# A change to a kernel

A Trainium2 kernel in Tile. Each change is traced through the code before it is run; then its result is given, and at the end why.

## The inputs

From the reference program:

~~~python
D_MODEL = 2048
BATCH = 1
SEQ = 512
DEPTH = 1
CHUNK = 64
MEM_TOKENS = 256
NORM_EPS = 1e-6
GDN_HEAD_DIM = 128
GDN_WIDTH = D_MODEL // 2
GDN_HEADS = GDN_WIDTH // GDN_HEAD_DIM
GDN_CONV = 4
GDN_COLS = 4 * GDN_WIDTH + 2 * GDN_HEADS
RWKV_HEAD_DIM = 64
RWKV_WIDTH = D_MODEL - GDN_WIDTH
RWKV_HEADS = RWKV_WIDTH // RWKV_HEAD_DIM
RWKV_DECAY_RANK = 64
RWKV_AAA_RANK = 64
RWKV_GATE_RANK = 160
RWKV_GN_EPS = 64e-5
RWKV_COLS = 3 * RWKV_WIDTH + RWKV_DECAY_RANK + RWKV_AAA_RANK + RWKV_GATE_RANK
IN_PROJ_COLS = GDN_COLS + RWKV_COLS
XA_HEADS = 4
XA_HEAD_DIM = D_MODEL // XA_HEADS
D_FF = 4 * D_MODEL
kernel_name = "hybrid_gdn_rwkv7_xattn_block"
~~~

The reference program's inputs, by name, type and shape:

~~~text
x: float32 [1, 512, 2048]
mem: float32 [1, 256, 2048]
norm_mix: float32 [1, 2048]
w_in: float32 [1, 2048, 7472]
gdn_conv_w: float32 [1, 4, 3072]
gdn_A_log: float32 [1, 8]
gdn_dt_bias: float32 [1, 8]
gdn_norm_w: float32 [1, 128]
rwkv_mu: float32 [1, 3360]
rwkv_w0: float32 [1, 1024]
rwkv_w2: float32 [1, 64, 1024]
rwkv_a0: float32 [1, 1024]
rwkv_a2: float32 [1, 64, 1024]
rwkv_g2: float32 [1, 160, 1024]
rwkv_k_k: float32 [1, 1024]
rwkv_k_a: float32 [1, 1024]
rwkv_r_k: float32 [1, 16, 64]
rwkv_ln_w: float32 [1, 1024]
rwkv_ln_b: float32 [1, 1024]
w_out: float32 [1, 2048, 2048]
norm_xattn: float32 [1, 2048]
norm_mem: float32 [1, 2048]
xattn_wq: float32 [1, 2048, 2048]
xattn_wk: float32 [1, 2048, 2048]
xattn_wv: float32 [1, 2048, 2048]
xattn_wo: float32 [1, 2048, 2048]
norm_mlp: float32 [1, 2048]
mlp_w_up: float32 [1, 2048, 8192]
mlp_w_down: float32 [1, 8192, 2048]
norm_final: float32 [2048]
~~~

## The kernel

This version passes the check below. Parts that the changes do not touch are left out, as marked.

~~~python
import math
from contextlib import ExitStack
import numpy as np
import concourse.bass as bass
import concourse.tile as tile
from concourse import mybir
F32 = mybir.dt.float32
F32R = mybir.dt.float32r
AF = mybir.ActivationFunctionType
ALU = mybir.AluOpType
AX = mybir.AxisListType
PSUM = bass.MemoryType.PSUM
DRAM = bass.MemoryType.DRAM
P = 128
# ... lines 15 to 22 left out
for _n, _w in (("ident", 128), ("ones", 128), ("mA", 128),
               ("lv64", 2 * 64), ("cen", 64), ("sneg", 128), ("mbias", 128),
# ... lines 25 to 37 left out
def constants():
# ... lines 39 to 43 left out
    put("ident", np.eye(P))
# ... lines 45 to 54 left out
    put("cen", np.tile(np.eye(64) - 1.0 / 64, (2, 1)))
# ... lines 56 to 59 left out
def build(tc, I, out):
    nc = tc.nc
    V, S, GP, PE = nc.vector, nc.scalar, nc.gpsimd, nc.tensor
# ... lines 63 to 68 left out
    pq_cm = tc.tile_pool(name="pq", bufs=1)
    pq = pq_cm.__enter__()
# ... lines 71 to 74 left out
    cst = pq.tile([P, NCST - NC0], F32, name="cst")
# ... lines 76 to 84 left out
    ident, ones = K("ident"), K("ones")
# ... lines 86 to 93 left out
    def psb(nm, tag="mx", bufs=2):
        return tile_of(ps, [P, 512], F32, tag, nm, bufs)
    def mm(o, l, r, start=True, stop=True):
        PE.matmul(o, l, r, start=start, stop=stop)
# ... lines 98 to 100 left out
    def split(src, hi, lo, gain=None):
        if gain is None:
            S.copy(hi, src)
# ... lines 104 to 117 left out
    def wload(src):
        raw = wraw()
        nc.sync.dma_start(raw if len(src.shape) == 2 else raw.rearrange("p (a b) -> p a b", b=P), src)
# ... lines 121 to 123 left out
    def gemm(pt, wsrc, nk, hi, lo):
        for h in range(nk // 8):
            wh, wl = wload(wsrc[:, h * 1024:(h + 1) * 1024] if nk > 8 else wsrc)
            for kk in range(8):
                k = h * 8 + kk
                sl = slice(kk * P, (kk + 1) * P)
# ... lines 130 to 134 left out
    state = {"table": "", "dma": 0.0, "shape": None}
    CROSS = 150.0
    def tile_of(pool, shape, dt, tag, nm, bufs):
        t = pool.tile(shape, dt, tag=tag, name=nm, bufs=bufs)
# ... lines 139 to 157 left out
    DV, AC, GS, TE, SY = (Lane(e, k) for e, k in ((V, "DVE"), (S, "ACT"), (GP, "POOL"), (PE, "PE"), (nc.sync, "SP")))
    def cost(op):
        eng, nm, _, a, k, out, ins, _ = op
        n = out.free_size()
        if eng == "PE":
            l = ins[0]
            if l.dtype == F32R:
                return n * 0.417 + (13.3 if state["shape"] is None else 120.0)
            sh = (l.partition_size(), l.free_size())
            sw = 0 if state["shape"] == sh or sh == (128, 128) else 100
            if nm == "transpose":
                return sw + (110 if sh[0] > 64 else 40)
            if sh == (64, 64):
# ... lines 171 to 176 stand in the diff
                return 60 + 0.3 * n
            if nm == "tensor_scalar":
                return 210 + 0.45 * n
            if nm == "tensor_tensor_scan":
                return 90 + 2.2 * n
            return 190 + 1.05 * n if nm == "scalar_tensor_tensor" else 154 + 1.05 * n
        if eng == "ACT":
            need = {AF.Tanh: "e", AF.Ln: "l", AF.Exp: "e"}.get(a[2] if len(a) > 2 else None)
            return (140 + 0.885 * n + 80 * sum(isinstance(x, bass.AP) for x in k.values())
                    + (40 if len(a) > 2 else 0) + (1283 if need and need != state["table"] else 0))
        if eng == "POOL":
# ... lines 188 to 198 left out
    def issue(op):
# ... lines 200 to 203 left out
        if eng == "SP":
            clock[eng] = t + (620 if any(x.tensor.name[:2] in ("bg", "nd") for x in [out] + ins) else 330)
            size = math.prod(out.shape) * 4
            state["dma"] = max(state["dma"], t + 330) + size / 300
            t, eng = max(state["dma"] + 700, t + 2900) + slack[1], "DMA"
# ... lines 209 to 211 left out
        if eng == "PE":
            state["shape"] = None if ins[0].dtype == F32R else (ins[0].partition_size(), ins[0].free_size())
        if eng == "ACT" and len(a) > 2 and a[2] in (AF.Tanh, AF.Ln, AF.Exp):
            state["table"] = "l" if a[2] == AF.Ln else "e"
# ... lines 216 to 260 left out
        yield AC.activation(o, x, AF.Ln, bias=eps, scale=scale)
# ... lines 262 to 265 left out
    def split_(src, hi, lo, gain=None):
        if gain is None:
            yield AC.copy(hi, src)
# ... lines 269 to 274 left out
    def sums_(pt, which, sq):
        yield lambda: not lock
        lock.append(pt)
        hi, lo = (tile_of(pm, [P, 512], F32R, t, f"{t}_{pt.tensor.name}", 1) for t in ("sumh", "suml"))
        yield from split_(sq, hi, lo)
        yield TE.matmul(pt, which, lo, start=True, stop=False)
        yield TE.matmul(pt, which, hi, start=False, stop=True)
# ... lines 282 to 291 left out
    def tl(tag, w=512, bufs=1, shape=None):
        cnt[0] += 1
        return tile_of(pm, shape or [P, w], F32, tag, f"{tag}_{cnt[0]}", bufs)
# ... lines 295 to 314 left out
    def rawload(i):
# ... lines 316 to 318 left out
        o = raws[i] if len(wq[i][1].shape) == 2 else raws[i].rearrange("p (a b) -> p a b", b=M)
        return SY.dma_start(o, wq[i][1])
    def loader():
        w = nm = 0
        for i, (kind, _) in enumerate(wq):
            yield lambda: i in raws
            if kind == "w":
                if w in (2, 3):
                    hi, lo = (tile_of(pm, [P, 1024], F32R, t, f"w{t}", 1) for t in ("BK", "AR", "GA", "GB")[2 * w - 4:2 * w - 2])
# ... lines 328 to 366 left out
    def xload(k):
        xr[k] = tl(("gq", "gk", "gv", "gz", "gkn", "gqn", "gEs", "gEG", "gqd", "gAq", "gkt", "tA", "E2", "k", "kp", "Kt")[k])
# ... lines 369 to 377 left out
    def xsum():
# ... lines 379 to 388 left out
        pt = psb("pss", "scr", 1)
        yield TE.matmul(pt, ones, acc, start=True, stop=True)
        yield from rsq_(rstd, pt, 1.0 / 2048, b_eps6)
    dp = pq.tile([P, 28], F32, name="dp")
    omu, nA = dp[:, 0:27], dp[:, 27:28]
    hw0, ha0, hka, hgnw, hconv = (cols(n) for n in ("w0", "a0", "ka", "gnw", "conv"))
    onesr = pq.tile([P, P], F32R, name="onesr")
    bonesr = pq.tile([P, P], F32R, name="bonesr")
    def derived():
        yield DV.tensor_scalar(out=omu, in0=cols("mu"), scalar1=-1.0, scalar2=1.0, op0=ALU.mult, op1=ALU.add)
        for t in (hw0, ha0, hka, hgnw, hconv):
            yield DV.tensor_scalar(out=t, in0=t, scalar1=0.5, scalar2=None, op0=ALU.mult)
        yield after("consts")
        yield DV.tensor_copy(onesr, ones)
# ... lines 403 to 408 stand in the diff
    def evict(n, pt):
        yield after("rstd")
        yield lambda: bool(yfree)
        b = yfree.pop(0)
        yield DV.tensor_tensor(out=ybuf[b][:, 3:515], in0=pt, in1=rstd, op=ALU.mult)
        ys[n] = b
        events.add(("py", n))
    def gemm_(pts, his, los, first, nk=KD, left=None):
        w = len(pts)
        for h in range(nk // 8):
            for j in range(w):
                yield half(first + h * w + j)
            for kk in range(8):
                k = h * 8 + kk
                sl = slice(kk * P, (kk + 1) * P)
# ... lines 424 to 426 left out
                for j, pt in enumerate(pts):
                    wh, wl = halves[first + h * w + j]
                    yield TE.matmul(pt, wh[:, sl], his[k], start=(k == 0), stop=False)
                    yield TE.matmul(pt, wh[:, sl], los[k], start=False, stop=False)
                    yield TE.matmul(pt, wl[:, sl], his[k], start=False, stop=(k == nk - 1))
# ... lines 432 to 436 left out
    def projections():
# ... lines 438 to 441 left out
        for n in range(2, NIN):
            if n == NSQ[3] + 3:
# ... lines 444 to 446 left out
                yield TE.matmul(pt[:, 0:M], ones, mc[:, 0:M], start=True, stop=False)
                yield TE.matmul(pt[:, 0:M], ones, mc[:, M:2 * M], start=False, stop=True)
# ... lines 449 to 456 left out
        for i, (n, h) in enumerate(kpo):
# ... lines 458 to 463 left out
            for k in range(8 * h, 8 * h + 8):
                yield lambda: len(mhl) > k
                sl = slice(k % 8 * P, k % 8 * P + P)
                ab = [TE.matmul(pt, wh[:, sl], mhl[k], start=k == 0, stop=k == KD - 1),
                      TE.matmul(pt[:, 0:M], wl[:, sl], mhl[k][:, 0:M], start=False, stop=False)]
# ... lines 469 to 475 left out
        for i in range(2 * KD):
# ... lines 477 to 480 left out
            pts = [psb(f"kq{n}_{g}_{hh}", ("mm", "mg")[hh], 2) for hh in range(2)]
            for hh, pt in enumerate(pts):
                for d in range(4):
                    k = g * 8 + hh * 4 + d
                    sl = slice((hh * 4 + d) * P, (hh * 4 + d + 1) * P)
                    ab = [TE.matmul(pt, wh[:, sl], khl[k], start=d == 0, stop=d == 3),
                          TE.matmul(pt[:, 0:M], wl[:, sl], khl[k][:, 0:M], start=False, stop=False)]
# ... lines 488 to 490 left out
    def kevict(n, pt, hi, lo):
# ... lines 492 to 496 left out
        yield AC.copy(u, pt[:, M:2 * M])
        yield DV.tensor_tensor(out=t, in0=pt[:, 0:M], in1=u, op=ALU.add)
        yield DV.tensor_tensor(out=t, in0=t, in1=mw, op=ALU.mult)
# ... lines 500 to 504 left out
    def qevict(i, pts):
        yield lambda: bool(yfree)
        b = yfree.pop(0)
        for hh, pt in enumerate(pts):
            o = ybuf[b][:, hh * M:(hh + 1) * M]
            yield AC.copy(o, pt[:, 0:M])
# ... lines 511 to 518 left out
        yield DV.scalar_tensor_tensor(out=o, in0=y[:, 3:515], scalar=omu[:, mi:mi + 1],
                                      in1=o, op0=ALU.mult, op1=ALU.add)
        yfree.append(ys.pop(n))
    wa = pq.tile([P, T], F32, name="wa")
    sgh, sgl, sst = (pq.tile([P, T], F32R, name=n) for n in ("sgh", "sgl", "sst"))
    RT = pq.tile([P, 4, 3, 8], F32, name="RT")
    Rd = pd.tile([64, T], F32, name="Rd", tag="Rd")
    def rows():
# ... lines 527 to 529 left out
        g8 = slice(32, 40)
        b8 = slice(64, 72)
        yield after("rstd")
        yield AC.activation(nA, col("alog"), AF.Exp)
        yield DV.tensor_scalar(out=nA, in0=nA, scalar1=-1.0, scalar2=None, op0=ALU.mult)
# ... lines 535 to 542 left out
        yield AC.activation(sg1, sg1, AF.Tanh, scale=0.5)
        yield DV.tensor_scalar(out=sg1, in0=sg1, scalar1=0.5, scalar2=0.5, op0=ALU.mult, op1=ALU.add)
# ... lines 545 to 549 left out
        yield DV.tensor_scalar(out=y2[0:32, :], in0=y2[0:32, :], scalar1=0.5, scalar2=0.5,
                               op0=ALU.mult, op1=ALU.add)
        yield AC.copy(sst[0:32, :], y2[0:32, :])
        yield AC.copy(sst[64:96, :], y2[0:32, :])
        yield DV.tensor_tensor(out=y2[0:32, :], in0=y2[0:32, :], in1=sst[0:32, :].bitcast(F32), op=ALU.subtract)
        yield AC.copy(sst[32:64, :], y2[0:32, :])
        x_, e_ = short(t="st"), tl("gkn")
        yield DV.tensor_scalar(out=x_[g8, :], in0=y2[g8, :], scalar1=col("dtb")[g8, :], scalar2=None, op0=ALU.add)
        yield DV.scalar_tensor_tensor(out=e_[g8, :], in0=x_[g8, :], scalar=-1.0, in1=x_[g8, :],
                                      op0=ALU.mult, op1=ALU.min)
        yield AC.activation(e_[g8, :], e_[g8, :], AF.Exp)
        yield AC.activation(e_[g8, :], e_[g8, :], AF.Ln, bias=b_one[g8, :])
        yield DV.scalar_tensor_tensor(out=x_[g8, :], in0=x_[g8, :], scalar=0.0, in1=e_[g8, :],
                                      op0=ALU.max, op1=ALU.add)
        yield DV.tensor_scalar(out=x_[g8, :], in0=x_[g8, :], scalar1=nA[g8, :], scalar2=None, op0=ALU.mult)
        yield DV.tensor_tensor_scan(out=R[g8, :], data0=rs128[g8, :], data1=x_[g8, :], initial=0.0,
                                    op0=ALU.mult, op1=ALU.add)
# ... lines 567 to 569 left out
        yield DV.tensor_tensor(out=t3[g8], in0=R3[g8, :, P - 1:P].broadcast_to([8, 4, P]),
                               in1=R3[g8], op=ALU.subtract)
        yield AC.activation(R[96:104, :], tail[g8, :], AF.Exp)
        yield DV.tensor_scalar(out=R[b8, :], in0=R[b8, :], scalar1=0.5, scalar2=0.5, op0=ALU.mult, op1=ALU.add)
        pt = psb("prt", "scg", 1)
        for c in range(4):
            yield TE.transpose(pt[:, c * P:(c + 1) * P], R[:, c * P:(c + 1) * P], ident)
        yield SY.dma_start(Rd, R[32:96, :])
        yield DV.tensor_copy(RT, pt.rearrange("p (c a b) -> p c a b", a=4, b=32)[:, :, 1:4, 0:8])
    hA, hB = HALF = slice(0, 64), slice(64, 128)
    solving = []
    TAU = [0] * 4 + [1] * 4
    def pairs(*lists):
# ... lines 583 to 590 stand in the diff
        for y in ybuf:
            yield GS.memset(y[:, 0:3], 0.0)
# ... lines 593 to 600 stand in the diff
            for r0 in range(0, zr.shape[0], P):
                m = min(P, zr.shape[0] - r0)
                yield SY.dma_start(zr[r0:r0 + m], zb[0:m, 0:zr.shape[1]])
    def views(z):
        full = z.rearrange("(g s) -> g s", s=4160)[:, 0:4096].rearrange("g (r c) -> r g c", c=64)
        blk = z.rearrange("(q u) -> q u", u=1040)[:, 0:1024].rearrange("q (r c) -> q r c", c=64)[:, :, 0:16]
        return full, blk
    def inverse_blocks(nm, store, m, tags, temps, ready, out, moved=False):
        np_ = 4 * m
        nd = pd.tile([m * 4160], F32, name=f"nd{nm}", tag=f"nd{nm}")
        full, blk = views(nd)
# ... lines 612 to 617 left out
        yield GS.memset(s1[0:np_, 256:512], 0.0)
        yield GS.memset(s1[0:np_, 256:512:17], 1.0)
        yield SY.dma_start(D, blk)
        for j in range(15):
            w = 15 - j
            t = s2[0:np_, 0:w * (j + 1)].rearrange("p (a b) -> p a b", b=j + 1)
            yield GS.tensor_tensor(out=t, in0=D[:, j, j + 1:16].unsqueeze(2).broadcast_to([np_, w, j + 1]),
                                   in1=Td[:, j:j + 1, 0:j + 1].broadcast_to([np_, w, j + 1]), op=ALU.mult)
            yield GS.tensor_tensor(out=Td[:, j + 1:16, 0:j + 1], in0=Td[:, j + 1:16, 0:j + 1], in1=t, op=ALU.add)
        Ud = D
        yield GS.tensor_copy(Ud, Td.rearrange("p a b -> p b a"))
        solving.pop()
        yield ready
        Tm, Tt = (tl(t)[:, 0:m * 32].rearrange("p (c t) -> p c t", t=64) for t in tags[1:])
        for t, b in (("T", Td), ("U", Ud)):
            yield SY.dma_start(views(bg[m, t])[1], b)
        for t, dst in (("T", Tm), ("U", Tt)):
            full = views(bg[m, t])[0]
            n = m // 2
            for z in (0, 1):
                if t == "T" or not moved:
                    yield SM.dma_start(dst[HALF[z]], full[:, z * n:z * n + n, :])
                else:
                    for c in (0, n // 2):
                        yield SM.dma_start(dst[HALF[z ^ (c > 0)], c:c + n // 2, :],
                                           full[:, z * n + c:z * n + c + n // 2, :])
        out += [Tm, Tt]
    def inverse_levels(nm, Tm, Tt, N3, tags, big):
# ... lines 646 to 648 left out
        def prod(a, b, out, l, r):
            return TE.matmul(out[HALF[b]], l[HALF[a]], r[HALF[a]], start=True, stop=True)
        for l in range(2):
            mk = K("lv64")[:, l * 64:(l + 1) * 64].unsqueeze(1).broadcast_to([P, 2, 64])
            xt = tl(tags[0])
            X = v(xt)
            px = [psb(f"{nm}x{l}", "mg"), psb(f"{nm}w{l}", "mg")]
            pr = lambda c, r: prod(r, r ^ c // 2, col64(px[c // 2], c % 2), N3[:, c, r * 64:r * 64 + 64], Tm[:, c, :])
            yield from pairs([pr(*x) for x in L], [pr(*x) for x in H])
# ... lines 658 to 660 left out
            tx = lambda c, a, b, o, n: prod(a, b, col64(o, n), Tt[:, c, :], X[:, c, :])
            xt_ = lambda c, a, b, o, n: prod(a, b, col64(o, n), X[:, c, :], Tt[:, c, :])
            if l == 0:
                yield from pairs([tx(c, r, r, A, 4 + c) for c, r in L] + [xt_(c, r, r, A, c) for c, r in L + H],
# ... lines 665 to 667 left out
                yield DV.tensor_tensor(out=Tt, in0=Tt, in1=v(A), op=ALU.add)
                for a, b, x in ((hA, hB, 64), (hB, hA, 0)):
                    yield AC.copy(big[b, 2:4, x:x + 64], Tt[a, 2:4])
        yield from pairs([p for c in (0, 1) for p in (tx(c, 0, 0, A, c), xt_(c, 1, 1, A, c))],
                         [p for c in (2, 3) for p in (tx(c, 1, 0, B, c - 2), xt_(c, 0, 1, B, c - 2))])
        for f, pt in ((0, A), (2, B)):
            yield DV.tensor_tensor(out=Tm[hA, f:f + 2], in0=Tm[hA, f:f + 2], in1=v(pt)[hA, 0:2], op=ALU.add)
        for f, pt, x in ((0, A, Tt[hB, 0:2]), (2, B, big[hB, 2:4, 64:128])):
            yield DV.tensor_tensor(out=big[hB, f:f + 2, 64:128], in0=x, in1=v(pt)[hB, 0:2], op=ALU.add)
        ys_ = [prod(0, 1, col64(B, 4 + c), N3[:, c, 64:128], Tm[:, c, :]) for c in range(4)]
        us = [xt_(c, c // 2, 0, (A, B)[c // 2], 2 + c % 2) for c in (0, 2, 1, 3)]
        for p in zip(us, ys_):
            yield from p
        Y = xt[:, 256:512]
        yield DV.tensor_copy(Y[hB], B[hB, 256:512])
        for f, pt, x in ((0, A, Tt[hA, 0:2]), (2, B, big[hA, 2:4, 0:64])):
            yield DV.tensor_tensor(out=big[hA, f:f + 2, 0:64], in0=x, in1=v(pt)[hA, 2:4], op=ALU.add)
        for c in range(4):
            yield TE.matmul(col64(A, 4 + c)[hA], Y[hB, c * 64:(c + 1) * 64], big[hB, c, 64:128], start=True, stop=True)
        yield DV.tensor_copy(big[hA, :, 64:128], v(A[:, 256:512])[hA])
    def rwkv(j):
        base = 3 + 7 * j
        js = slice(j * P, (j + 1) * P)
        lw = tl("lw", P)
        yield SM.dma_start(lw, I["w2a2"][:, js])
        c3 = lambda a: a.rearrange("p (c t) -> p c t", t=64)
# ... lines 694 to 696 left out
        yield [TE.matmul(pW, lw[0:64, :], wa[0:64, :], start=True, stop=True),
               TE.matmul(pA, lw[64:128, :], wa[64:128, :], start=True, stop=True)]
        tw = short()
        yield AC.activation(tw, pW, AF.Tanh, scale=0.5, bias=hw0[:, j:j + 1])
        tA = tl("tA")
        yield AC.activation(tA, pA, AF.Tanh, scale=0.5, bias=ha0[:, j:j + 1])
        yield DV.tensor_scalar(out=tw, in0=tw, scalar1=-0.5 * C, scalar2=-0.5 * C, op0=ALU.mult, op1=ALU.add)
        Lg = short()
        yield DV.tensor_tensor_scan(out=Lg, data0=K("rst64"), data1=tw, initial=0.0, op0=ALU.mult, op1=ALU.add)
        E1 = tl("E1", shape=[P, 8, 65])
        yield DV.memset(E1[:, :, 0:1], 1.0)
        yield AC.activation(E1[:, :, 1:65], c3(Lg), AF.Exp)
        E2 = tl("E2")
        yield AC.activation(E2, Lg, AF.Exp, scale=-1.0)
# ... lines 711 to 713 left out
        yield AC.activation(sq, k_, AF.Square, scale=col("kk", j))
# ... lines 715 to 717 left out
        yield DV.tensor_scalar(out=kp, in0=tA, scalar1=-1.0, scalar2=hka[:, j:j + 1], op0=ALU.add, op1=ALU.mult)
        yield DV.scalar_tensor_tensor(out=kp, in0=kp, scalar=1.0, in1=k_, op0=ALU.add, op1=ALU.mult)
# ... lines 720 to 722 left out
        yield DV.scalar_tensor_tensor(out=kk, in0=k_, scalar=col("kk", j), in1=sq, op0=ALU.mult, op1=ALU.mult)
# ... lines 724 to 727 left out
        if j:
            yield after("po", j - 1)
        lam = tl("lam", 8, 2)
        yield DV.tensor_copy(lam.unsqueeze(2), E1[:, :, 64:65])
        BK = tl("BK", shape=[P, 8, 2, 64])
        kE = short()
        yield DV.scalar_tensor_tensor(out=kE, in0=kk, scalar=0.5, in1=E2, op0=ALU.mult, op1=ALU.mult)
        AR = tl("AR", shape=[P, 8, 2, 64])
        yield DV.scalar_tensor_tensor(out=AR[:, :, 0, :], in0=c3(kk), scalar=-1.0, in1=E1[:, :, 0:64],
                                      op0=ALU.mult, op1=ALU.mult)
        yield DV.tensor_tensor(out=AR[:, :, 1, :], in0=c3(r_), in1=E1[:, :, 1:65], op=ALU.mult)
        for h, a, b in ((hA, 0, 1), (hB, 1, 0)):
            yield DV.scalar_tensor_tensor(out=BK[h, :, a, :], in0=c3(tA)[h], scalar=1.0, in1=c3(kE)[h],
                                          op0=ALU.add, op1=ALU.mult)
            yield DV.tensor_tensor(out=BK[h, :, b, :], in0=c3(kp)[h], in1=c3(E2)[h], op=ALU.mult)
        flat = lambda a: a.rearrange("p a b -> p (a b)")
        G = [tl(f"G{nm}", shape=[P, 8, P]) for nm in "AB"]
        GA, GB = G
        for q in range(2):
            pgs = [psb(f"pg{nm}{j}_{q}") for nm in "AB"]
            for c in range(4):
                for pg, h in zip(pgs[::-1], (hB, hA)):
                    yield TE.matmul(pg[:, c * P:(c + 1) * P], flat(BK[h, q * 4 + c]), flat(AR[h, q * 4 + c]),
                                    start=True, stop=True)
            for pg, g in zip(pgs, G):
                yield DV.tensor_tensor(out=g[:, q * 4:q * 4 + 4, :], in0=pg.rearrange("p (c t) -> p c t", t=P),
                                       in1=K("mA").unsqueeze(1).broadcast_to([P, 4, P]), op=ALU.mult)
        def store(full):
            yield SY.dma_start(full[:, 0:8, :], GA[hA, :, 0:64])
            yield SY.dma_start(full[:, 8:16, :], GB[hB, :, 0:64])
        inv = []
        chain(inverse_blocks(f"ri{j}", store, 16, ("k", "r", "E2"), lambda: (short(), short(240)), lambda: True, inv,
                             True), 1, ("ri", j))
        yield DV.scalar_tensor_tensor(out=kp, in0=r_, scalar=col("rk", j), in1=kp, op0=ALU.mult, op1=ALU.mult)
        pb = psb(f"pb{j}")
        yield from sums_(pb, bonesr, kp)
        if j:
            yield after("end", j - 1)
        bon = tl("bon")
        yield DV.tensor_tensor(out=bon, in0=pb, in1=v_, op=ALU.mult)
        events.add(("bon", j))
        CS = [slice(c * 64, (c + 1) * 64) for c in range(8)]
# ... lines 770 to 783 stand in the diff
        pat = [psb(f"pat{j}"), psb(f"pau{j}", "scr", 1)]
        tr = lambda h, c: prod(h, h ^ TAU[c], pat[TAU[c]][:, CS[c % 4]], AR[:, c, 0, :], ident[:, HALF[h]])
        vs = [prod(h, 1 - h, pv[:, CS[c]], v_[:, CS[c]], K("cen")) for h, c in L4 + H4]
# ... lines 787 to 807 stand in the diff
            yield SL.dma_start(lg[r * 32:r * 32 + 32, P:2 * P], I["g2b"][:, js])
        yield after("ri", j)
        Tt = inv[1]
        Tm = inv[0]
        for l in range(2):
            X = c3(tl("k"))
            mk = K("lv64")[:, l * 64:(l + 1) * 64].unsqueeze(1).broadcast_to([P, 4, 64])
            px = [psb(f"ri{j}x{l}"), psb(f"ri{j}w{l}")]
            pr = lambda h, c: prod(h, h ^ TAU[c], px[TAU[c]][:, CS[c % 4]], G[h][:, c, 0:64], Tm[:, c, :])
            yield from pairs([pr(*x) for x in L4], [pr(*x) for x in H4])
            for f in (0, 1):
                yield DV.tensor_tensor(out=X[:, f * 4:f * 4 + 4], in0=c3(px[f])[:, 0:4], in1=mk, op=ALU.mult)
            p2 = psb(f"ri{j}u{l}")
            up = [prod(h ^ TAU[c], h ^ TAU[c], p2[:, CS[c]], X[:, c, :], Tt[:, c, :]) for h, c in L4 + H4]
            if l == 0:
                p1 = [psb(f"ri{j}s{l}", "scr", 1), psb(f"ri{j}t{l}")]
                pr = lambda h, c: prod(h ^ TAU[c], h, p1[TAU[c]][:, CS[c % 4]], Tt[:, c, :], X[:, c, :])
                yield from pairs([pr(*x) for x in L4] + up, [pr(*x) for x in H4])
                for f in (0, 1):
# ... lines 827 to 851 stand in the diff
        yield AC.copy(lgs[0:96, 0:2 * P], lg[0:96, :])
        yield AC.copy(lgs[96:128, 0:P], lg[96:128, 0:P])
# ... lines 854 to 888 stand in the diff
        pvr = psb(f"pvr{j}", "scr", 1)
        yield from sums_(pvr, bonesr, sq)
        yield from rsq_(sq, pvr, 1.0 / 64, b_gn)
        pg = psb(f"pgt{j}", "scr", 1)
        gh, gl, gs = lgs[:, 0:P], lgs[:, 2 * P:3 * P], lgs[0:96, P:2 * P]
        for n, (l, r) in enumerate(((gh, sgh), (gh, sgl), (gl, sgh), (gs, sst[0:96]))):
            yield TE.matmul(pg, l, r, start=n == 0, stop=n == 3)
        yield DV.tensor_tensor(out=cen, in0=cen, in1=sq, op=ALU.mult)
        yield AC.activation(cen, cen, AF.Identity, scale=col("lnw", j), bias=col("lnb", j))
        yield DV.tensor_tensor(out=cen, in0=cen, in1=bon, op=ALU.add)
        yield DV.tensor_tensor(out=cen, in0=pg, in1=cen, op=ALU.mult)
        events.add(("end", j))
        yield SL.dma_start(mixd[8 + j], cen)
    def gdn(h):
        base = 3 + 7 * h + 3
        gsh = lambda w=512: short(w, "sg")
        c3 = lambda a: a.rearrange("p (c t) -> p c t", t=P)
# ... lines 906 to 919 left out
        def normed(x, bias, tag, nm):
            sq = gsh()
            yield AC.activation(sq, x, AF.Square)
            pn = psb(f"gn{h}_{nm}", "mg")
# ... lines 924 to 931 left out
        yield SL.dma_start(E, Rd[h:h + 1, :].broadcast_to([P, T]))
        yield SL.dma_start(B, Rd[32 + h:33 + h, :].broadcast_to([P, T]))
# ... lines 934 to 937 left out
        yield DV.tensor_copy(eg.unsqueeze(2), c3(EG)[:, :, P - 1:P])
        for c in range(4):
            cs = slice(c * P, (c + 1) * P)
            yield DV.scalar_tensor_tensor(out=E[:, cs], in0=E[:, cs], scalar=RT[:, c, 0, h:h + 1],
# ... lines 942 to 944 left out
        yield GS.tensor_tensor(out=c3(Es), in0=c3(E), in1=K("sneg").unsqueeze(1).broadcast_to([P, 4, P]), op=ALU.mult)
        kn = yield from normed(k_, None, "gkn", 0)
        kb = tl("gk")
        yield DV.tensor_tensor(out=kb, in0=kn, in1=B, op=ALU.mult)
        pkk = psb(f"pkk{h}", "mg")
        for c in range(4):
            cs = slice(c * P, (c + 1) * P)
            yield TE.matmul(pkk[:, cs], kn[:, cs], kb[:, cs], start=True, stop=True)
        NTm = Es
        yield DV.tensor_tensor(out=NTm, in0=pkk, in1=Es, op=ALU.mult)
        def store(full):
            yield SY.dma_start(full[:, 0:4, :], c3(NTm)[hA, :, 0:64])
            yield SY.dma_start(full[:, 4:8, :], c3(NTm)[hB, :, 64:128])
# ... lines 958 to 963 left out
        yield DV.tensor_tensor(out=wd, in0=kb, in1=EG, op=ALU.mult)
        yield DV.tensor_tensor(out=qd, in0=qn, in1=EG, op=ALU.mult)
        pqk = psb(f"pqk{h}", "mg")
        for c in range(4):
            cs = slice(c * P, (c + 1) * P)
            yield TE.matmul(pqk[:, cs], kn[:, cs], qn[:, cs], start=True, stop=True)
        Aq = tl("gAq")
        yield DV.tensor_tensor(out=Aq, in0=pqk, in1=E, op=ALU.mult)
        pkt = psb(f"pkt{h}", "mg")
        for c in range(4):
            cs = slice(c * P, (c + 1) * P)
            yield TE.transpose(pkt[:, cs], kn[:, cs], ident)
        kt = tl("gkt")
        yield DV.tensor_tensor(out=c3(kt), in0=c3(pkt), in1=RT[:, :, 2, h:h + 1].broadcast_to([P, 4, P]), op=ALU.mult)
# ... lines 978 to 980 left out
        for c in range(4):
            cs = slice(c * P, (c + 1) * P)
            yield TE.transpose(pvt[:, cs], v_[:, cs], ident)
        vb = tl("gv")
        yield DV.tensor_tensor(out=c3(vb), in0=c3(pvt), in1=RT[:, :, 1, h:h + 1].broadcast_to([P, 4, P]), op=ALU.mult)
# ... lines 986 to 988 left out
        yield AC.activation(zt, z, AF.Tanh, scale=0.5)
        zs = tl("gz")
        yield DV.scalar_tensor_tensor(out=zs, in0=zt, scalar=1.0, in1=z, op0=ALU.add, op1=ALU.mult)
        yfree.append(ys.pop(base + 3))
        yield after("gi", h)
        Tm, Tt = inv
        N3 = c3(NTm)
        yield from inverse_levels(f"gi{h}", Tm, Tt, N3, ("gkn", "gk", "gqn"), TtG)
        vns, Ss = tl("gE"), tl("gEG")
        for c in range(4):
            cs = slice(c * P, (c + 1) * P)
            r1 = vb[:, cs]
            if c > 0:
                p1 = psb(f"gs1_{h}_{c}", "scg", 1)
                yield TE.matmul(p1[:, 0:P], wd[:, cs], Ss[:, cs], start=True, stop=True)
                r1 = short(P, "sg")
                yield DV.tensor_tensor(out=r1, in0=vb[:, cs], in1=p1[:, 0:P], op=ALU.subtract)
            p2 = psb(f"gs2_{h}_{c}", "scg", 1)
            yield TE.matmul(p2[:, 0:P], TtG[:, c, :], r1, start=True, stop=True)
            yield DV.tensor_copy(vns[:, cs], p2[:, 0:P])
            if c == 3:
                break
            p3 = psb(f"gs3_{h}_{c}", "scg", 1)
            yield TE.matmul(p3[:, 0:P], kt[:, cs], vns[:, cs], start=True, stop=True)
            nx = slice((c + 1) * P, (c + 2) * P)
            if c == 0:
                yield DV.tensor_copy(Ss[:, nx], p3[:, 0:P])
            else:
                yield DV.scalar_tensor_tensor(out=Ss[:, nx], in0=Ss[:, cs], scalar=eg[:, c:c + 1], in1=p3[:, 0:P],
                                              op0=ALU.mult, op1=ALU.add)
        po = psb(f"gpo{h}", "scg", 1)
        for c in range(4):
            cs = slice(c * P, (c + 1) * P)
            yield TE.matmul(po[:, cs], vns[:, cs], Aq[:, cs], start=True, stop=c == 0)
            if c > 0:
                yield TE.matmul(po[:, cs], Ss[:, cs], qd[:, cs], start=False, stop=True)
        o = tl("gkt")
        yield AC.copy(o, po)
# ... lines 1027 to 1031 left out
        yield DV.tensor_tensor(out=o, in0=o, in1=sq, op=ALU.mult)
        yield DV.scalar_tensor_tensor(out=o, in0=o, scalar=hgnw, in1=zs, op0=ALU.mult, op1=ALU.mult)
# ... lines 1034 to 1060 left out
    def memnorm(pt, mw):
# ... lines 1062 to 1064 left out
        yield AC.copy(mrs, mw)
# ... lines 1066 to 1102 left out
    HA, HB = slice(0, M), slice(M, 2 * M)
    comb = [[None] * 8 for _ in range(7)]
    B11, T1, T2, T3, T4, B22, B21 = range(7)
    def put(i, k, src):
        t = comb[i][k]
        S.copy(t[:, HA], src)
# ... lines 1109 to 1125 left out
    def strassen(nm, pool, src, ks, done, used=None, first=False, wide=(), sums=None):
        w = len(ks) * P
        def raw(p_, tag, bufs, i):
            cnt[0] += 1
            r = p_.tile([P, 1024], F32, tag=tag, name=f"{tag}_{cnt[0]}", bufs=bufs)[:, 0:w] \
                if p_ is pw else p_.tile([P, pool[1]], F32, tag=tag, name=f"{tag}_{cnt[0]}", bufs=bufs)[:, 0:w]
# ... lines 1132 to 1134 left out
        def product(i, tag, a):
# ... lines 1136 to 1139 left out
            pt = psb(f"{nm}_{i}", tag)
            pa_ = pt[:, HA]
            last = len(ks) - 1
            for zs in (range(last), range(last, last + 1)) if first else (range(last + 1),):
                for z in zs:
                    k, sl = ks[z], slice(z * P, z * P + P)
# ... lines 1146 to 1159 left out
        def add(o, a, b, op=ALU.add):
# ... lines 1161 to 1172 left out
        p1 = product(B11, "mx", a11)
        c1 = sums[0] if sums else sl2()
        c11, c12 = u1, u4 = c1[:, HA], c1[:, HB]
        S.copy(u1, p1[0])
        for x in p1[1:]:
# ... lines 1178 to 1204 left out
        p3 = product(B22, "mg", s4)
        plus(c12, u4, p3)
# ... lines 1207 to 1218 left out
    def spread(*which):
        for i, k in which:
            comb[i][k] = (btile if k < 3 or i == B21 and k < 6 else act_tile)(f"ob{i}_{k}")
# ... lines 1222 to 1232 left out
    def vmultiply(s):
        kind, n, h = vsteps[s]
        wh, wl = wts.pop(s)
        if kind == "v":
# ... lines 1237 to 1239 left out
            for k in range(h * 8, h * 8 + 8):
                sl = slice(k % 8 * P, k % 8 * P + P)
# ... lines 1242 to 1247 left out
        if h == 0:
            banks[n] = [psb(f"vo{n}_{mt}", ("mg", "mm")[n % 2]) for mt in range(2)]
        for mt in range(2):
            for e in range(2):
                d = h * 2 + e
                sl = slice(e * 512, e * 512 + 512)
# ... lines 1254 to 1258 left out
    def leave(s):
# ... lines 1260 to 1262 left out
        if kind == "v":
# ... lines 1264 to 1268 left out
            S.copy(u, pt[:, M:2 * M])
# ... lines 1270 to 1273 left out
        for mt, pt in enumerate(banks.pop(n)):
            ev = sl2()
            S.copy(ev, pt)
# ... lines 1277 to 1287 left out
    for s in range(64):
        items = [(i, k) for i, k in made_at.get(s, ())]
        for i, k in items:
            comb[i][k] = (btile if k < 3 or i == B21 and k < 6 else act_tile)(f"ob{i}_{k}")
# ... lines 1292 to 1302 left out
        for t, x in srcs:
            S.copy(t[:, HA], x)
# ... lines 1305 to 1364 left out
    prob = [btile(f"pr{m}", F32) for m in range(16)]
# ... lines 1366 to 1368 left out
    def attend(pt, wh, wl, half):
        for kk in range(4 * half, 4 * half + 4):
            sl = slice(kk * P, (kk + 1) * P)
# ... lines 1372 to 1375 left out
    def softmax(t):
        g, pts, probs = turn[0]
        mx, nb, sm = (pl.tile([P, 2], F32, tag=f"{x}1", name=f"{x}{g}_{t}", bufs=4) for x in ("mx", "nb", "sm"))
# ... lines 1379 to 1381 left out
        for e, pr in enumerate(prs):
            S.activation(pr, pts[t][:, e * M:(e + 1) * M], AF.Exp, bias=nb[:, e:e + 1], scale=rcol[:, t:t + 1],
                         accum_out=sm[:, e:e + 1])
        V.reciprocal(out=sm, in_=sm)
        for e, pr in enumerate(prs):
            V.tensor_scalar(out=pr, in0=pr, scalar1=sm[:, e:e + 1], scalar2=None, op0=ALU.mult)
        probs += prs
    def turned():
        g, _, probs = turn.pop(0)
        for e in range(2):
            for mt in range(2):
                pt = psb(f"ptr{g}_{e}_{mt}", "mm", 2)
                for t in range(4):
                    PE.transpose(pt[:, t * P:(t + 1) * P], probs[t * 2 + e][:, mt * P:(mt + 1) * P], ident)
                kk = (g * 2 + e) * 2 + mt
                S.copy(phi[kk], pt)
                V.tensor_tensor(out=plo[kk], in0=pt, in1=phi[kk].bitcast(F32), op=ALU.subtract)
    for g in range(2):
        banks = (("mm", 2), ("mg", 2), ("mg", 2), ("mm", 2)), (("scr", 1), ("scg", 1), ("mx", 2), ("mx", 2))
        pts = [psb(f"sc{g}_{t}", *banks[g][t]) for t in range(4)]
# ... lines 1402 to 1436 left out
    def alloc(ks):
        for i in range(7):
            for k in ks:
                made[0] += 1
                comb[i][k] = (act_tile if made[0] <= 32 else btile)(f"cb{i}_{k}")
# ... lines 1442 to 1489 left out
    for p in range(32):
# ... lines 1491 to 1496 left out
        def used(i):
# ... lines 1498 to 1501 left out
            if 3 < p < 8 and i == T1:
                c = slice((p - 4) * P, (p - 3) * P)
# ... lines 1504 to 1515 left out
        strassen(f"up{p}", (pu, 1024), [I["w_up"][p, i] for i in range(4)], list(range(8)), square, used, p == 0,
                 range(7) if 0 < p < 31 else ())
    dcomb = {e: {i: [] for i in (T1, T2, T3, T4)} for e in range(1, 7)}
    def downpair(e, k):
# ... lines 1520 to 1530 left out
        for j, r in enumerate((a, b)):
# ... lines 1532 to 1534 left out
            for half, t in zip(uhl, (hi, lo)):
# ... lines 1536 to 1538 left out
        for i, src, x, y in ((T1, HA, a[:, HB], a[:, HA]), (T2, HA, b[:, HB], a[:, HA]),
                             (T3, HB, b[:, HB], a[:, HB]), (T4, HA, b[:, HA], a[:, HA])):
            sub(a[:, src], x, y)
            t = btile(f"dt{i}_{f}")
# ... lines 1543 to 1551 left out
    def downunit(e, g, aside):
# ... lines 1553 to 1560 left out
        def product(i, a, tag):
            hi, lo = wsplit()
            split(a, hi, lo)
            pt = psb(f"d{e}_{g}_{i}", tag, 2)
            for q in range(2):
                o = pt[:, q * M:q * M + M]
                for k in range(4):
                    sl = slice(q * 512 + k * P, q * 512 + k * P + P)
# ... lines 1569 to 1574 left out
        two = lambda a: a.rearrange("p (q t) -> p q t", t=M)
# ... lines 1576 to 1583 left out
        p1 = product(B11, a11, "mm")
# ... lines 1585 to 1589 left out
        S.copy(u1, p1)
        add(0, HA, p1)
# ... lines 1592 to 1601 left out
        p3 = product(B22, a12, "mx")
# ... lines 1603 to 1606 left out
        add(0, HB, p3)
# ... lines 1608 to 1622 left out
    for e in range(7):
        uh, ul = uhl[0][e * 8:], uhl[1][e * 8:]
        for g in range(4):
# ... lines 1626 to 1628 left out
            else:
                for n in range(4 * g, 4 * g + 4):
                    pt = psb(f"dn{e}_{n}", "mm", 2)
                    gemm(pt, I["w_dn"][e, n], 8, uh, ul)
                    V.tensor_tensor(out=hres[n], in0=hres[n], in1=pt, op=ALU.add)
                    for _ in range(2):
                        next(beside, None)
            for _ in beside:
# ... lines 1637 to 1643 left out
    def multiply(s):
# ... lines 1645 to 1648 left out
        for k in range(8):
            sl = slice(k * P, k * P + P)
# ... lines 1651 to 1680 left out
    for s in range(32):
# ... lines 1682 to 1698 left out
        for _ in range((s > 18) + (18 < s < 24)):
# ... lines 1700 to 1704 left out
    for b in range(2):
        c = slice(M + b * P, M + b * P + P)
# ... lines 1707 to 1710 left out
    row = psb("row")
    diag = sl2(M)
    V.tensor_scalar(out=diag[:, 0:P], in0=ident, scalar1=rcol[:, 0:1], scalar2=None, op0=ALU.mult)
    S.activation(diag[:, P:M], ident, AF.Copy, scale=rcol[:, 1:2])
    mm(row[:, HA], ones, diag)
    S.copy(rstd[:, HB], row[:, HA])
    done = sorted([(7 * i, i) for i in range(NGP)] + [(4 * (i - NGP), i) for i in range(NGP, KD)])
    for i, (_, n) in enumerate(done):
# ... lines 1719 to 1728 left out
def layout(inputs):
# ... lines 1730 to 1736 left out
    def tiles(w):
        kd, nd = w.shape[0] // P, w.shape[1] // P
# ... lines 1739 to 1747 left out
    for j in range(8):
        s = slice(j * P, (j + 1) * P)
# ... lines 1750 to 1753 left out
    def put(name, arr, rows=slice(0, P)):
# ... lines 1755 to 1776 left out
    put("dtb", a["gdn_dt_bias"][0].reshape(8, 1), slice(32, 40))
# ... lines 1778 to 1816 left out
~~~

## The check

Each version is built for the chip and then run in the instruction-level simulator with its race detector on. The run must end, and the outputs must be finite and agree with the reference within bounds. A version can fail by a data race, a semaphore race, a deadlock, NaN or inf, wrong values, a read of memory that it has not written, or a refusal by the build. The simulator fills memory that was never written with NaN and refuses most reads of bytes that still belong to an earlier tile. Tile gives a tile its slot at its first write; tiles of one tag take their slots in the order in which the code first writes them, while other ready work may be reordered; a deadlock over slots is found when the kernel is built.

## Change 1, to the kernel above

~~~diff
--- before.py
+++ after.py
@@ -171,6 +171,8 @@
                 return sw + (32 if op[5].tensor.name[:2] in ("ri", "gi", "pa", "pv", "pu", "pw", "pk", "po", "pp") else 59)
             if sh[0] < 128 and n == 512:
                 return sw + 530
+            if sh == (128, 64):
+                return sw + (100 if state["shape"] != sh else 60)
             return sw + (115 if sh[0] < 128 and n == 128 else 2 * max(n * 0.84, 114))
         if eng == "DVE":
             if nm == "memset":
@@ -403,6 +405,7 @@
         yield DV.memset(bonesr.bitcast(F32), 0.0)
         for h in (slice(0, 64), slice(64, 128)):
             yield DV.tensor_copy(bonesr[h, h], ones[h, h])
+            yield DV.tensor_copy(eye[h], ident[h, h])
     ybuf = [pm.tile([P, 515], F32, name=f"y{i}") for i in range(NY)]
     yfree = list(range(NY))
     ys = {}
@@ -583,8 +586,11 @@
         for i in range(0, max(map(len, lists)), 2):
             for l in lists:
                 yield from l[i:i + 2]
-    WTz = pq.tile([P, 7, P], F32, name="WTz")
-    BTz = pq.tile([P, 7, P], F32, name="BTz")
+    WTs = pq.tile([P, 7, 64], F32, name="WTs")
+    Wn = pq.tile([P, 6, 64], F32, name="Wn")
+    Mc = pq.tile([P, 6, 64], F32, name="Mc")
+    BKB = pq.tile([P, 512], F32, name="BKB")
+    eye = pq.tile([P, 64], F32, name="eye")
     TtG = pq.tile([P, 4, P], F32, name="TtG")
     bg = {(m, t): pd.tile([m * 4160], F32, name=f"bg{m}{t}", tag=f"bg{m}{t}") for m in (16, 8) for t in "TU"}
     def zeros():
@@ -593,8 +599,6 @@
         zb = tl("v")
         yield DV.memset(zb, 0.0)
         yield lambda: len(xhi) == KD
-        yield GS.memset(WTz, 0.0)
-        yield GS.memset(BTz, 0.0)
         yield GS.memset(TtG, 0.0)
         for (n, t), z in bg.items():
             zr = z.rearrange("(r c) -> r c", r=130)
@@ -770,14 +774,13 @@
         L4, H4 = [(h, c) for c in range(4) for h in (0, 1)], [(h, c) for c in range(4, 8) for h in (0, 1)]
         def prod(a, b, out, l, r):
             return TE.matmul(out[HALF[b]], l[HALF[a]], r[HALF[a]], start=True, stop=True)
-        Kt = tl("Kt")
+        BKt = [tl("Kt"), BKB]
         pks = [psb(f"pk{nm}_{j}") for nm in "AB"]
         for c in range(8):
             for h, pk in zip((hB, hA), pks[::-1]):
                 yield TE.transpose(pk[:, CS[c]], flat(BK[h, c]), ident[h, h])
-        for h, x, y, pk in ((hA, 0, hB, pks[0]), (hB, 64, hA, pks[1])):
-            yield AC.copy(BTz[h, :, x:x + 64], c3(pk)[h, 0:7])
-            yield AC.copy(Kt[y], pk[y])
+        for t, pk in zip(BKt, pks):
+            yield AC.copy(t, pk)
         if j:
             yield after("end", j - 1)
         pv = psb(f"pv{j}")
@@ -787,21 +790,18 @@
         yield from pairs([tr(*x) for x in L4], vs)
         yield from (tr(*x) for x in H4)
         UV = tl("BK", shape=[P, 2, 512])
-        U, VV = UV[:, 0], UV[:, 1]
-        yield AC.copy(VV, pv)
+        for h in (0, 1):
+            yield AC.copy(UV[HALF[1 - h], h], pv[HALF[1 - h]])
         At = tl("kp")
         for f in (0, 1):
             yield AC.copy(At[:, f * 256:f * 256 + 256], pat[f][:, 0:256])
-        pak, pkv = [psb(f"pak{j}"), psb(f"pal{j}", "scr", 1)], psb(f"pkv{j}")
-        kv = lambda h, c: prod(1 - h, 1 - h ^ (1 - TAU[c]), pak[1 - TAU[c]][:, CS[c % 4]], G[h][:, c, 0:64], VV[:, CS[c]])
-        yield from pairs([kv(*x) for x in H4], [kv(*x) for x in L4] +
-                         [prod(1 - h, h, pkv[:, CS[c]], Kt[:, CS[c]], VV[:, CS[c]]) for h, c in (L4 + H4)[:14]])
+        pak = [psb(f"pak{j}"), psb(f"pal{j}", "scr", 1)]
+        kv = lambda h, c: prod(1 - h, 1 - h ^ (1 - TAU[c]), pak[1 - TAU[c]][:, CS[c % 4]], G[h][:, c, 0:64], UV[:, h, CS[c]])
+        yield from pairs([kv(*x) for x in H4], [kv(*x) for x in L4])
         AkV = tl("tA")
         for f in (0, 1):
             yield AC.copy(AkV[:, f * 256:f * 256 + 256], pak[1 - f][:, 0:256])
         Qs = tl("Qs")
-        yield DV.tensor_tensor(out=c3(Qs)[:, 1:8], in0=c3(pkv)[:, 0:7],
-                               in1=lam[:, 0:7].unsqueeze(2).broadcast_to([P, 7, 64]), op=ALU.mult)
         lg = tl("lg", 2 * P)
         yield SL.dma_start(lg[:, 0:P], I["g2a"][:, js])
         for r in range(3):
@@ -827,25 +827,31 @@
                     c = slice(f * 4, f * 4 + 4)
                     yield DV.tensor_tensor(out=Tm[:, c], in0=Tm[:, c], in1=c3(p1[f])[:, 0:4], op=ALU.add)
             else:
-                pov = psb(f"pov{j}")
-                yield from pairs(up, [prod(1 - h, h, pov[:, CS[c]], VV[:, CS[c]], G[h][:, c, 64:128]) for h, c in L4 + H4])
+                yield from pairs([p for p, (h, c) in zip(up, L4 + H4) if c < 4], [p for p, (h, c) in zip(up, L4 + H4) if c > 3])
             yield DV.tensor_tensor(out=Tt, in0=Tt, in1=c3(p2), op=ALU.add)
-        ov = tl("Kt")
-        SWAP = ((slice(0, P), slice(0, P), slice(0, 256)), (hA, hB, slice(256, 512)), (hB, hA, slice(256, 512)))
-        for o, i, c in SWAP:
-            yield AC.copy(ov[i if c.start else o, c], pov[o, c])
         pq_ = [psb(f"pu{j}"), psb(f"pwt{j}")]
-        pr = lambda h, c: (prod(h ^ TAU[c], h, pq_[TAU[c]][:, CS[c % 4]], Tt[:, c, :], AkV[:, CS[c]]),
-                           prod(h ^ TAU[c], h, pq_[TAU[c]][:, CS[c % 4 + 4]], At[:, CS[c]], Tt[:, c, :]))
-        l, r = ([p for x in z for p in pr(*x)] for z in (L4, H4))
-        yield from pairs(l[0::2] + l[5::2], r[0::2] + r[1::2])
-        for h in (0, 1):
-            for f in (0, 1):
-                c = slice(f * 4 or 1, f * 4 + 4)
-                yield AC.copy(WTz[HALF[h], c.start - 1:c.stop - 1, h * 64:h * 64 + 64],
-                              c3(pq_[f])[HALF[h], c.start - f * 4 + 4:8])
+        pw_ = psb(f"pwn{j}", "scr", 1)
+        u0 = lambda h, c: prod(h ^ TAU[c], h, pq_[TAU[c]][:, CS[c % 4]], Tt[:, c, :], AkV[:, CS[c]])
+        wn = lambda h, c: prod(h ^ TAU[c], h, pq_[TAU[c]][:, CS[4 + (c - 1) % 3]], Tt[:, c, :], At[:, CS[c]])
+        wt = lambda h, c: prod(h ^ TAU[c], h, pw_[:, CS[c - 1]], At[:, CS[c]], Tt[:, c, :])
+        hs = lambda f, *cs: [f(h, c) for c in cs for h in (0, 1)]
+        yield from pairs(hs(u0, 0, 1, 2, 3) + hs(wn, 1, 2, 3) + hs(wt, 1, 2, 3),
+                         hs(wt, 4, 5, 6, 7) + hs(u0, 4, 5, 6, 7) + hs(wn, 4, 5, 6))
         for f in (0, 1):
-            yield DV.tensor_copy(U[:, f * 256:f * 256 + 256], pq_[f][:, 0:256])
+            for h in (0, 1):
+                yield DV.tensor_copy(UV[HALF[h], h, f * 256:f * 256 + 256], pq_[f][HALF[h], 0:256])
+            yield AC.copy(Wn[:, 3 * f:3 * f + 3], c3(pq_[f])[:, 4:7])
+        yield AC.copy(WTs, c3(pw_)[:, 0:7])
+        pd_, pm_ = psb(f"pkv{j}"), psb(f"pmc{j}")
+        for c in range(7):
+            for h in (0, 1):
+                yield TE.matmul(pd_[HALF[h], CS[c]], BKt[h][:, CS[c]], UV[:, h, CS[c]], start=True, stop=True)
+        yield DV.tensor_tensor(out=c3(Qs)[:, 1:8], in0=c3(pd_)[:, 0:7],
+                               in1=lam[:, 0:7].unsqueeze(2).broadcast_to([P, 7, 64]), op=ALU.mult)
+        for c in range(1, 7):
+            for h in (0, 1):
+                yield prod(h, h, pm_[:, CS[c - 1]], Wn[:, c - 1, :], BKt[h][:, CS[c]])
+        yield DV.tensor_tensor(out=Mc, in0=c3(pm_)[:, 0:6], in1=eye.unsqueeze(1).broadcast_to([P, 6, 64]), op=ALU.add)
         if j < 7:
             chain(rwkv(j + 1), 3)
         lgs = tile_of(pm, [P, 3 * P], F32R, "lgs", f"lgs{j}", 1)
@@ -854,35 +860,29 @@
         yield DV.tensor_tensor(out=lgs[:, 2 * P:3 * P], in0=lg[:, 0:P], in1=lgs[:, 0:P].bitcast(F32), op=ALU.subtract)
         yield DV.tensor_tensor(out=lgs[64:96, P:2 * P], in0=lg[64:96, P:2 * P], in1=lgs[64:96, P:2 * P].bitcast(F32),
                                op=ALU.subtract)
-        for c in range(7):
-            if c > 0:
-                p1 = psb(f"rs1_{j}_{c}", "scr", 1)
-                yield TE.matmul(p1[:, 0:64], WTz[:, c - 1, :], Qs[:, CS[c]], start=True, stop=True)
-                yield DV.tensor_tensor(out=U[:, CS[c]], in0=p1[:, 0:64], in1=U[:, CS[c]], op=ALU.add)
+        for c in range(1, 7):
             p3 = psb(f"rs3_{j}_{c}", "scr", 1)
-            lm, nx = lam[:, c:c + 1], CS[c + 1]
-            if c > 0:
-                yield DV.scalar_tensor_tensor(out=Qs[:, nx], in0=Qs[:, CS[c]], scalar=lm, in1=Qs[:, nx],
-                                              op0=ALU.mult, op1=ALU.add)
-            yield TE.matmul(p3[:, 0:64], BTz[:, c, :], U[:, CS[c]], start=True, stop=True)
-            yield DV.scalar_tensor_tensor(out=Qs[:, nx], in0=p3[:, 0:64], scalar=lm, in1=Qs[:, nx],
-                                          op0=ALU.mult, op1=ALU.add)
-        p1 = psb(f"rs1_{j}_7", "scr", 1)
-        yield TE.matmul(p1[:, 0:64], WTz[:, 6, :], Qs[:, CS[7]], start=True, stop=True)
-        yield DV.tensor_tensor(out=U[:, CS[7]], in0=p1[:, 0:64], in1=U[:, CS[7]], op=ALU.add)
+            yield [prod(h, h, p3[:, 0:64], Mc[:, c - 1, :], Qs[:, CS[c]]) for h in (0, 1)]
+            yield DV.scalar_tensor_tensor(out=Qs[:, CS[c + 1]], in0=p3[:, 0:64], scalar=lam[:, c:c + 1],
+                                          in1=Qs[:, CS[c + 1]], op0=ALU.mult, op1=ALU.add)
         if j < 7:
             yield after("front", j + 1)
-        pos = [psb(f"po{j}", "scr", 1), psb(f"pp{j}")]
-        oq = lambda h, c: TE.matmul(pos[TAU[c]][HALF[h ^ TAU[c]], CS[c % 4]], Qs[HALF[h], CS[c]], AR[HALF[h], c, 1, :],
-                                    start=c in (3, 7), stop=False)
-        ou = lambda h, c: TE.matmul(pos[TAU[c]][HALF[h ^ TAU[c]], CS[c % 4]], U[HALF[h], CS[c]],
-                                    G[h][HALF[h], c, 64:128], start=False, stop=c in (3, 7))
-        of = lambda f, *cs: [f(h, c) for c in cs for h in (0, 1)]
-        yield from pairs(of(oq, 7, 6, 5, 4), of(oq, 3, 2, 1) + of(ou, 0))
-        yield from pairs(of(ou, 4, 5, 6, 7), of(ou, 1, 2, 3))
+        p1 = psb(f"pp{j}", "scr", 1)
+        for c in range(1, 8):
+            for h in (0, 1):
+                yield prod(h, h, p1[:, CS[c]], WTs[:, c - 1, :], Qs[:, CS[c]])
+        po = psb(f"po{j}")
+        for c in range(7, 0, -1):
+            for h in (0, 1):
+                yield TE.matmul(po[HALF[h], CS[c]], Qs[HALF[h], CS[c]], AR[HALF[h], c, 1, :], start=c == 7, stop=False)
+        for h in (0, 1):
+            u = UV[HALF[h], h, 64:512]
+            yield DV.tensor_tensor(out=u, in0=p1[HALF[h], 64:512], in1=u, op=ALU.add)
+        for c in range(8):
+            for h in (0, 1):
+                yield TE.matmul(po[HALF[h], CS[c]], UV[:, h, CS[c]], G[h][:, c, 64:128], start=False, stop=c == 7)
         cen = short(t="st")
-        for o, i, c in SWAP:
-            yield DV.tensor_tensor(out=cen[o, c], in0=pos[c.start > 0][i, 0:256], in1=ov[i, c], op=ALU.add)
+        yield DV.tensor_copy(cen, po)
         events.add(("po", j))
         sq = tl("Qs")
         yield AC.activation(sq, cen, AF.Square)
~~~

### Trace

1. The diff, hunk by hunk.
- Cost model: a branch for `sh == (128, 64)`; a timing estimate.
- `derived()`: `eye[h]` copied from `ident[h, h]`.
- `pq` pool: `WTz`, `BTz` replaced by `WTs` [P,7,64], `Wn`, `Mc` [P,6,64], `BKB` [P,512], `eye` [P,64].
- `zeros()`: two GpSimd memsets removed.
- `BKt = [tl("Kt"), BKB]`: whole copies of both `pk` banks.
- `UV[:, h]` holds U on `HALF[h]`, V on `HALF[1 - h]`; `pkv` products removed.
- `pov`, `ov` removed; new products `u0`, `wn` into `pq_`, `wt` into `pw_` (tag "scr"); `pd_`, `pm_` (tag "mx"); `Mc`.
- Recurrence: one list of two `prod` into `p3` per step.
- Output: `p1` ("scr"), a single bank `po` ("mx"), `cen` copied from `po`.

2. SBUF. Old: 2 x 7 x 128 x 4 = 7168 bytes per partition. New: 1792 + 1536 + 1536 + 2048 + 256 = 7168 bytes. The total is unchanged.

3. `eye`. The name is bound after `derived` is defined; the generator body looks it up when it runs, and the scheduler call is left out. Partitions 0:64 get `ident[0:64, 0:64]`, 64:128 get `ident[64:128, 64:128]`; all 128 partitions are written. The removed memsets covered only `WTz` and `BTz`; `yield lambda: len(xhi) == KD` stays in front of the `TtG` memset.

4. `BKt` and `UV` contents. `BK[hA]` holds (B, K) in slots 0, 1; `BK[hB]` holds (K, B). After the transpose `pks[0]` has B on partitions 0:64 and K on 64:128, `pks[1]` the reverse. All eight `CS[c]` are written on 128 partitions, so the full copy reads written bytes. `pv` holds head h's V on `HALF[1 - h]`, copied to `UV[HALF[1 - h], h]`. `kv` reads `UV[:, h]` on half `1 - h`, which is that V. The K=128 product `BKt[h][:, CS[c]]` with `UV[:, h, CS[c]]` is B^T U0 + K^T V for head h. `UV[HALF[h], h]` is filled for f = 0, 1, columns 0:512, before it.

5. Algebra. Old step: U = U0 + W Q, Q' = lam (Q + B^T U + K^T V). New: `Qs[c+1] = lam_c * pd_[c]`, plus lam_c times `Mc^T Q`, with `Mc` = W^T B + I, so `Mc^T Q` = B^T W Q + Q. The two forms agree. Indices of `Wn`: c = 1, 2, 3 go to `pq_[0]` columns `CS[4 + (c - 1) % 3]` = 4, 5, 6; c = 4, 5, 6 give (3, 4, 5) % 3 = 0, 1, 2, columns 4, 5, 6 of `pq_[1]`. `Wn[:, 3f:3f+3]` therefore holds chunk c at c - 1. `wt` puts chunk c at `CS[c - 1]`, c = 1..7, and `WTs` copies 0:7. Every column read was written.

6. Slots. "mx" has two: `p2` (l = 1) is released by the `Tt` add; `pq_` take both and are freed by their copies; `pd_`, `pm_` follow and are read before `chain(rwkv(j + 1), 3)`. "scr": `pw_`, six `p3`, `p1`, `pvr` in turn, each read before the next is written. `po` is first written after `after("front", j + 1)` and its remaining work needs `p1` and `UV`. Where "front" is set is left out. No cycle shows in the printed lines.

7. Written-bits of `po`. Order c = 7..1: `start=c == 7` for h = 0 clears the bank on quadrants 0, 1, for h = 1 on quadrants 2, 3. Chunks 6..1 find clear bits and overwrite. In the second loop c = 0 overwrites, c = 1..7 add. The Trainium skill (PSUM — Partial Sum Buffer) allows this: one first-matmul flag per bank and quadrant, disjoint columns. The sum closes correctly.

8. TensorE row tiles in one bank. The same page states that different row tiles cannot access one bank together and that software must order them; the measured error is for one bank and quadrant. Tile gives two TensorE instructions queue order only, which does not cover different row tiles. The passing code routes by `TAU`: in `px`, bank 0 gets row half h into column half h, bank 1 gets row h into column `h ^ 1`, so each (bank, output half) is written from one row tile only. Do the new products keep that?
- `u0`, `wn`: bank `pq_[TAU[c]]`, row `h ^ TAU[c]`, column h. In bank 0 half 0 comes only from row 0; in bank 1 half 0 only from row 1. One row tile per bank and half.
- `pm_`, `p3`, `p1`, first loop of `po`: `prod(h, h, ...)`, half h always from row h.
- `wt`: `prod(h ^ TAU[c], h, pw_[:, CS[c - 1]], ...)`, all seven chunks into the one bank `pw_`. For c = 1..3, half 0 comes from row 0 and half 1 from row 1; for c = 4..7, half 0 comes from row 1 and half 1 from row 0. Each quadrant of `pw_` is written from two row tiles.

9. Running `pairs` by hand. List 1 has 8 `u0` + 6 `wn` + 6 `wt` = 20; list 2 has 8 `wt` + 8 `u0` + 6 `wn` = 22. Two from each per trip:
- i = 0: u0 c0, wt c4. i = 2: u0 c1, wt c5. i = 4: u0 c2, wt c6. i = 6: u0 c3, wt c7.
- i = 8: wn c1, u0 c4. i = 10: wn c2, u0 c5. i = 12: wn c3, u0 c6.
- i = 14: wt c1, u0 c7. i = 16: wt c2, wn c4. i = 18: wt c3, wn c5. i = 20: wn c6.
The last write of row 1 into half 0 of `pw_` is wt(0, 7); the first write of row 0 into that half is wt(0, 1). Thirteen matmuls lie between them: wt(1, 7), six `wn`, six `u0`. No semaphore and no read of `pw_` stands between them.

10. Does that distance order them? The Trainium skill (TensorE: Matmul & The Clock Gate) states that matmuls start and end in program order while different row tiles run concurrently. Among the thirteen are row-0 matmuls such as wt(1, 7) and wn(0, 1). wt(1, 7) ends after wt(0, 7) by that order, and the later row-0 matmuls use the same row tile and the same array cells as wt(1, 7). wt(0, 1) follows six further row-0 matmuls on that tile, so on the chip it cannot overlap wt(0, 7). How far the race detector credits such a chain the Trainium skill does not say; the suspicion shrinks but is not removed by a wait.

11. `po`, second loop: full-row K=128 matmuls after 64-row ones in the same bank. They need `UV[HALF[h], h, 64:512]` from the DVE add only for c >= 1; c = 0 follows the h = 1, c = 1 half-row matmul, but a 128-row matmul occupies both row halves, so it shares rows with its predecessor. `p1` is read by DVE while TensorE writes `po`, a different bank.

12. Operands. Each DVE instruction has one PSUM input; `p1[HALF[h]]` and `u` start on the same partition; `eye` is an SBUF broadcast along the free axis. `BKB`, `WTs` reuse across j is tracked on the same tiles; the head j+1 `BKt` copy follows head j's reads by tile dependency.

13. Weighing. Values, coverage, space and slots close. No fault is certain. The riskiest new access is the pair wt(0, 7) and wt(0, 1) in `pw_`, two row tiles into one bank and quadrant; the line that closes it is the `pairs(...)` call, which puts `hs(wt, 4, 5, 6, 7)` first in one list and `hs(wt, 1, 2, 3)` last in the other, thirteen matmuls apart. A pass is expected, with a PSUM bank conflict there as the likeliest failure.

Verdict before the run: it passes the check (chance of passing: 62 in 100).

### Result

The version failed with a data race.

~~~text
PsumBankConflict: PSUM bank conflict (core 0): PE WRITE(pwn0_1430) and the earlier PE WRITE(pwn0_1430) both use PSUM bank 4, partitions 0-31, and nothing orders them: the earlier instruction is PE instruction #692 and engine PE is only synchronized with PE instructions through #671. PSUM collision: two Tensor Engine matmuls from different row tiles (stationary operands at SBUF partitions 64 and 0, tiling mode 64x64) write the same PSUM bank quadrant (partitions 0-63 and 0-63) without ordering. The PE array runs different row tiles of one tiling mode concurrently; on trn2 this is NRT error 1004 (PSUM_COLLISION) at 4 or more fp32 columns per matmul and silently wrong sums at 1-2 columns.
Prior Instruction I-1453 :  PE Matmult out=[dt.float32@pwn0_1430_set+384:[[512, 64], [1, 64]]] in=[dt.float32@E2_78_1194_set+33216:[[512, 64], [1, 64]], dt.float32@kp_73_1105_set+33216:[[512, 64], [1, 64]]] start_tensor_calc=True stop_tensor_calc=True tile_size=(64, 64) tile_position=(64, 0) 
Current Instruction I-1469 :  PE Matmult out=[dt.float32@pwn0_1430_set:[[512, 64], [1, 64]]] in=[dt.float32@E2_78_1194_set+64:[[512, 64], [1, 64]], dt.float32@kp_73_1105_set+64:[[512, 64], [1, 64]]] start_tensor_calc=True stop_tensor_calc=True tile_size=(64, 64) tile_position=(0, 0) 
~~~

## Trying a fix

Step 8 found it: `wt` sends both row tiles into each quadrant of `pw_`. In the message, PE instruction #692 at offset 384, row 64, is wt(0, 7); the current write at offset 0, row 0, is wt(0, 1). Step 10's distance gives no ordering, since PE is synchronized only through #671.

~~~diff
--- before.py
+++ after.py
@@ -834,5 +834,5 @@
         u0 = lambda h, c: prod(h ^ TAU[c], h, pq_[TAU[c]][:, CS[c % 4]], Tt[:, c, :], AkV[:, CS[c]])
         wn = lambda h, c: prod(h ^ TAU[c], h, pq_[TAU[c]][:, CS[4 + (c - 1) % 3]], Tt[:, c, :], At[:, CS[c]])
-        wt = lambda h, c: prod(h ^ TAU[c], h, pw_[:, CS[c - 1]], At[:, CS[c]], Tt[:, c, :])
+        wt = lambda h, c: prod(h ^ TAU[c], h ^ TAU[c], pw_[:, CS[c - 1]], At[:, CS[c]], Tt[:, c, :])
         hs = lambda f, *cs: [f(h, c) for c in cs for h in (0, 1)]
         yield from pairs(hs(u0, 0, 1, 2, 3) + hs(wn, 1, 2, 3) + hs(wt, 1, 2, 3),
@@ -842,5 +842,7 @@
                 yield DV.tensor_copy(UV[HALF[h], h, f * 256:f * 256 + 256], pq_[f][HALF[h], 0:256])
             yield AC.copy(Wn[:, 3 * f:3 * f + 3], c3(pq_[f])[:, 4:7])
-        yield AC.copy(WTs, c3(pw_)[:, 0:7])
+        yield AC.copy(WTs[:, 0:3], c3(pw_)[:, 0:3])
+        for h in (0, 1):
+            yield AC.copy(WTs[HALF[h], 3:7], c3(pw_)[HALF[1 - h], 3:7])
         pd_, pm_ = psb(f"pkv{j}"), psb(f"pmc{j}")
         for c in range(7):
~~~

Each half of `pw_` is now written only from the row tile of the same half. For c = 4..7 the heads arrive swapped, and two ACT copies cross the halves, as the former `ov` copies did, so `WTs` keeps its contents. All seven chunks are covered, and no bank or SBUF byte is added. The remaining risk is a hidden fault, chiefly the change in `po` from 64-row to 128-row matmuls, or a slot cycle through left-out lines. Chance of passing: 81 in 100.

The patched version passed the check.

The run confirms that giving each half of `pw_` one row tile clears the race and that the swapped copies into `WTs` keep the outputs within bounds; the patched version was not run on a chip. It cures the fault without adding a wait or a bank, and every new product stays. It gives up one plain copy: three ACT copies now fill `WTs`, two of them across halves.

## Why change 1 failed

The deciding rule comes from the message and the Trainium skill (PSUM — Partial Sum Buffer): software must keep matmuls from different row tiles of one tiling mode that write the same bank and quadrant from running together. Before the change the same product went to `pq_[TAU[c]]`, so its bank changed together with its row half.

Chip harm is unsettled: overlap would raise error 1004, but the Trainium skill (TensorE: Matmul & The Clock Gate) reports matmuls ending in program order, which the checker does not credit across intervening matmuls.

The trace in hindsight. Step 8 found the fault: "Each quadrant of `pw_` is written from two row tiles." Step 9 named the exact pair, counted thirteen matmuls between them correctly, and noted "No semaphore and no read of `pw_` stands between them." Steps 10 and 13 then went wrong. Step 10 argued that on the chip wt(0, 1) "cannot overlap wt(0, 7)", while conceding that the suspicion "is not removed by a wait"; step 13 still called the `pairs(...)` call "the line that closes it". Issue distance was taken for ordering, though step 8 had already stated that queue order does not cover different row tiles.

Step 10's count holds: of the thirteen, seven are row-0 matmuls, wt(1, 7) and six further ones. Its claim that the later row-0 matmuls use the same array cells as wt(1, 7) is false for three of them: wt(1, 7) writes output half 1, as do u0(1, 4), u0(1, 5) and u0(1, 6), but wn(0, 1), wn(0, 2) and wn(0, 3) write output half 0, which is another column tile.

The trace named no second fault, and the patched version showed none: the mix of 64-row and 128-row matmuls in `po`, which step 11 accepted, passed.

To carry over. When matmuls that use only part of the array's rows are moved into one PSUM tile, list the row tile feeding each bank and quadrant. Give each quadrant a single row tile of one tiling mode, as the patch does, or order the two row tiles with a real wait or an explicit drain; distance in issue order does not count.
